# A change to a kernel

A Trainium2 kernel in raw Bass. Each change is traced through the code before it is run; then its result is given, and at the end why.

## The inputs

From the reference program:

~~~python
D_MODEL = 1024
BATCH = 1
SEQ = 512
DEPTH = 1
GRID_W = 64
CTX_LEN = 256
HG_HEADS = 4
HG_DK = 128
HG_DV = 128
HG_KEY = HG_HEADS * HG_DK
HG_VAL = HG_HEADS * HG_DV
HG_CHUNK = 64
ATT_HEADS = 8
ATT_KV_HEADS = 2
ATT_HEAD_DIM = 64
ATT_GROUPS = ATT_HEADS // ATT_KV_HEADS
ATT_Q = ATT_HEADS * ATT_HEAD_DIM
ATT_KV = ATT_KV_HEADS * ATT_HEAD_DIM
Q_BLOCK = 128
ROPE_AXIS_DIM = ATT_HEAD_DIM // 2
ROPE_THETA = 10000.0
N_EXPERTS = 16
EC_CAPACITY_FACTOR = 2
EXPERT_FF = 1024
IN_SPLITS = (HG_KEY, HG_KEY, HG_KEY, HG_VAL, HG_VAL, ATT_Q, ATT_KV, ATT_KV, D_MODEL, D_MODEL)
IN_COLS = 3 * HG_KEY + 2 * HG_VAL + ATT_Q + 2 * ATT_KV + 2 * D_MODEL
N_MOD = 6
NORM_EPS = 1e-6
HEAD_DIM = 64
N_ATTN_HEADS = 8
N_KV_GROUPS = 2
HEADS_PER_GROUP = N_ATTN_HEADS // N_KV_GROUPS
ATTN_WIDTH = N_ATTN_HEADS * HEAD_DIM
CONV_WIDTH = D_MODEL - ATTN_WIDTH
KV_WIDTH = N_KV_GROUPS * HEAD_DIM
N_BRANCH = 3
CMP_BLOCK = 32
CMP_STRIDE = 16
CMP_HIDDEN = 4 * HEAD_DIM
SEL_BLOCK = 64
WINDOW = 512
def setup_inputs(seed=0):
    out = dict(first_inputs(seed))
    for name, value in second_inputs(seed + 1).items():
        if name != "x":
            out[name + "_2"] = value
    return out
def setup_inputs(seed=0):
    import zlib
    import numpy as np
    out = dict(_drawn_inputs(seed))
    spreads = {}
    factors = {'ctx': 4.917,
     'b_mod': 3.23,
     'hg_norm_g': 3.653,
     'q_norm_g': 8.0,
     'k_norm_g': 8.0,
     'g_mix_norm_2': 3.026,
     'g_q_2': 8.0,
     'g_k_2': 8.0,
     'b_cmp1_2': 8.0,
     'b_cmp2_2': 30.916,
     'g_out_2': 4.507,
     'g_ffn_norm_2': 4.195}
    for name, (base, spread) in spreads.items():
        noise = np.random.default_rng([zlib.crc32(name.encode()), seed]).standard_normal(out[name].shape)
        drawn = base * np.exp(spread * noise) if base else spread * noise
        out[name] = __import__('jax').numpy.asarray(drawn.astype(out[name].dtype))
    for name, factor in factors.items():
        out[name] = (out[name] * factor).astype(out[name].dtype)
    return out
~~~

## The kernel

This version passes the check below. Parts that the changes do not touch are left out, as marked.

~~~python
import itertools
from contextlib import ExitStack
import numpy as np
import concourse.bass as bass
from concourse import mybir
F32 = mybir.dt.float32
F32R = mybir.dt.float32r
U8 = mybir.dt.uint8
U32 = mybir.dt.uint32
ALU = mybir.AluOpType
ACT = mybir.ActivationFunctionType
AX = mybir.AxisListType.X
NS = 8
# ... lines 14 to 23 left out
        self.sem, self.n, self.at, self.known, self.total = sem, 0, {}, False, 0
    def up(self, key=None):
        self.n += 1
        if key is not None:
            assert self.at.get(key, self.n) == self.n, key
            self.at[key] = self.n
        return 1
    def also(self, key):
        self.at[key] = self.n
# ... lines 33 to 47 left out
        self.nc, self.at, self.hi = nc, lo, hi
    def take(self, name, shape, dt=F32):
        words = -(-int(np.prod(shape[1:])) * mybir.dt.size(dt) // 4)
        words = -(-words // 8) * 8
        assert self.at + words <= self.hi, (name, self.at + words - self.hi)
        t = self.nc.alloc_sbuf_tensor_at(name, list(shape), dt, offset=BASE + 4 * self.at)
        self.at += words
        return t.ap()
class Ring:
    FIRST = (0, 6, 2, 0, 4, 3)
    ONCE = {7: "gathered", 15: "gathered", 19: "mixed"}
    def __init__(self, tensor, sems, units, more, once):
# ... lines 60 to 62 left out
        self.slots, self.value, self.before, self.free = [], [], [], {}
        at, n, turn, count = 0, 0, 0, [0] * len(self.places)
        holder = [None] * NS + [what for what, _ in more] + [self.ONCE[n] for n in self.ONCE]
        whole, cycle = self.number["gate"], []
        for i, (name, sources, k, width) in enumerate(units):
# ... lines 68 to 77 left out
            else:
                if cycle:
                    at, cycle = (at + turn % (NS + len(more))) % NS, []
                size, top = 1 if k * width <= 2048 else 2, 4 if i < whole else NS
                at = self.FIRST[i] if i < 6 else 0 if at + size > top or i in (6, whole) else at
# ... lines 83 to 85 left out
                at = (at + size) % NS if i > whole else at + size
# ... lines 87 to 97 left out
    def view(self, name):
        i = self.number[name]
        _, _, k, n = self.units[i]
# ... lines 101 to 159 left out
        for _ in range(more):
            next(filler, None)
def program(nc, d, out):
# ... lines 163 to 165 left out
    CONST, KEEP, HT, DYN, END = 16384, 18720, 28448, 34592, 53144
# ... lines 167 to 190 left out
    pT, st = m2.take("pT", [128, 6, 2, 2, 128]), m2.take("st", [128, 2, 6, 2, 2])
# ... lines 192 to 234 left out
    m7 = Area(nc, m6.at, END)
# ... lines 236 to 247 left out
    gat, q2 = m8.take("gat", [128, 4, 24]), m8.take("q2", [128, 4, 512])
# ... lines 249 to 253 left out
    m10 = Area(nc, HT, HT + 2056)
    kT2, slopes = m10.take("kT2", [128, 2, 512]), m10.take("slopes", [128, 8, 128], F32R)
    distR = Area(nc, HT + 4104, DYN).take("distR", [128, 512], F32R)
    m10 = Area(nc, DYN + 5216, END)
# ... lines 258 to 264 stand in the diff
    blkT, hdn = m10.take("blkT", [128, 16, 2, 2, 32]), m10.take("hdn", [128, 2, 256])
    hdk, tA2 = m10.take("hdk", [128, 256]), m10.take("tA2", [128, 128])
    m11 = Area(nc, HT, END)
    hR3, wR3 = m11.take("hR3", [128, 2, 8, 512], F32R), m11.take("wR3", [128, 2, 2, 1024], F32R)
    xR3, tmp = m11.take("xR3", [128, 2, 8, 512], F32R), m11.take("tmp", [128, 4, 512])
# ... lines 270 to 288 left out
    class Banks:
        def __init__(self, lo, hi):
            self.lo, self.hi, self.at = lo, hi, lo
        def take(self, T, key, freed, n=1):
            b = self.lo if self.at + n > self.hi else self.at
            self.at = b + n if b + n < self.hi else self.lo
            for sem_, value in dict.fromkeys(emptied[i] for i in range(b, b + n) if emptied[i]):
                T.wait_ge(sem_, value)
            emptied[b:b + n] = [freed] * n
            where[key] = b, n
            return bank(key)
    def by_eight(row, q):
        return row.rearrange("t (k p) -> t k p", k=8)[:, :, 64 * q:64 * q + 64]
    def bank(key):
        b, n = where.get(key, (0, 2))
        return PS[:, 512 * b:512 * (b + n)]
# ... lines 305 to 312 left out
    W = Ring(ring, [sem(f"w_slot{i}") for i in range(NS + len(more) + len(once))], weight_units(d), more, once)
# ... lines 314 to 322 left out
    pe_mm, act_hi, dve_lo = signal("pe_mm"), signal("act_hi"), signal("dve_lo")
# ... lines 324 to 326 left out
    pe_sel, act_sel, dve_sel = signal("pe_sel"), signal("act_sel"), signal("dve_sel")
# ... lines 328 to 331 left out
    def col_chunks(name, unit, n_tiles, tiles_of_unit, nk=8):
# ... lines 333 to 362 left out
    def parts(wR, chunks, n):
        _, _, ks, cs, _ = chunks[n]
# ... lines 365 to 367 left out
        at = (n + (chunks is not mix_chunks)) % 2
# ... lines 369 to 374 left out
    def pe(T):
# ... lines 376 to 498 left out
        def attention(pool, last):
            T.wait_ge(*act_in["qT", 3])
            def scores(u):
# ... lines 502 to 504 left out
                for g in range(2):
                    gs = slice(64 * g, 64 * g + 64)
# ... lines 507 to 515 left out
            def values(n):
                b = last.take(T, ("v", n), act_att["o", n])
                T.wait_ge(*act_att["pT", n, 1])
                for c in range(6):
                    for g in range(2):
                        mm = T.matmul(b[64 * g:64 * g + 64, 0:256], avs[:, c, 64 * g:64 * g + 64],
                                      pT[:, c, g].rearrange("p j q -> p (j q)"), start=(c == 0), stop=(c == 5))
                mm.then_inc(pe_att.sem, pe_att.up(("v", n)))
# ... lines 524 to 852 left out
        def second():
            pool = Banks(0, 8)
            for n, (key, *_) in enumerate(sec_chunks):
# ... lines 856 to 872 left out
                else:
# ... lines 874 to 879 left out
                    for i in range(4):
                        for k in range(2):
                            for j, (s, t) in enumerate(TERMS):
# ... lines 883 to 888 left out
        def select():
            early, pool, four = Banks(0, 8), Banks(4, 8), Banks(0, 4)
            T.wait_ge(*dve_sec["qn", 1])
            for i in range(4):
                b = early.take(T, ("q2T", i), act_sel["q2T", i])
                for j in range(4):
                    mm = turn(b[:, 128 * j:128 * j + 128], q2[:, i, 128 * j:128 * j + 128])
                mm.then_inc(pe_sel.sem, pe_sel.up(("q2T", i)))
            for v, src in enumerate((ksw, kww)):
# ... lines 898 to 900 left out
                mm.then_inc(pe_sel.sem, pe_sel.up(("k2T", v)))
            b = early.take(T, "vc2", act_sel["rinv"])
            for k in range(4):
                T.wait_ge(*act_sel["vc2", k])
                T.matmul(b, ones, sq[:, k % 2, :], start=(k == 0), stop=(k == 3)) \
                    .then_inc(pe_sel.sem, pe_sel.up(("vc2", k)))
# ... lines 907 to 914 left out
            mm.then_inc(pe_sel.sem, pe_sel.up("hdk"))
            for v in range(2):
                W.free["cmp", v] = pe_sel["hdk"]
            T.wait_ge(*act_sel["k2T", 1])
# ... lines 919 to 934 stand in the diff
                T.wait_ge(*act_sel["hdk"])
                for hh in range(2):
                    mm = turn(b[:, 128 * hh:128 * hh + 128], hdk[:, 128 * hh:128 * hh + 128])
                mm.then_inc(pe_sel.sem, pe_sel.up("hdn"))
            def compress2():
                T.wait_ge(*act_sel["hdn"])
                for v in range(2):
# ... lines 942 to 946 left out
                    mm.then_inc(pe_sel.sem, pe_sel.up(("kc", v)))
            def compress3():
                b = pool.take(T, "kcT", act_sel["kcT"])
                T.wait_ge(*dve_sel["kcn"])
                turn(b[:, 0:32], kcm[:, 0, :], 32).then_inc(pe_sel.sem, pe_sel.up("kcT"))
            def c_scores(i):
                T.wait_ge(*act_sel["kcT"])
                b = pool.take(T, ("cs", i), dve_sel["cs", i], 2)
                for j in range(4):
                    for g in range(2):
                        gs = slice(64 * g, 64 * g + 64)
                        mm = T.matmul(b[:, 512 * g + 32 * j:512 * g + 32 * j + 32], q2T[gs, j, 128 * i:128 * i + 128],
                                      kcT[gs, :], start=True, stop=True)
                mm.then_inc(pe_sel.sem, pe_sel.up(("cs", i)))
            def c_turn(i):
                b = pool.take(T, ("cpT", i), dve_sel["cpT", i], 2)
                T.wait_ge(*dve_sel["cp", i])
                for h in range(8):
# ... lines 965 to 975 stand in the diff
                i = sel_steps[m][0]
                b = pool.take(T, ("o2", i), dve_sel["mx", i])
                T.wait_ge(*dve_sel["cpT", i])
                for g in range(2):
                    gs = slice(64 * g, 64 * g + 64)
                    T.matmul(b[gs, :], kcm[:, 1, gs], cpT[:, 4 * g:4 * g + 4, :].rearrange("p j q -> p (j q)"),
                             start=True, stop=False)
                for v, vt in enumerate((ksw, kww)):
                    T.wait_ge(*act_sel["pT", m - 1 + v, 1 - v])
                    if v:
                        T.wait_ge(*dve_sel["pT", m, 1])
                    for c in range(i + 1):
                        for g in range(2):
                            mm = T.matmul(b[64 * g:64 * g + 64, :], vt[:, c, 128 + 64 * g:192 + 64 * g],
                                          pT2[v][:, c, g].rearrange("p j q -> p (j q)"), start=False,
                                          stop=(v == 1 and c == i))
                mm.then_inc(pe_sel.sem, pe_sel.up(("o", i)))
            def square2(i):
# ... lines 994 to 997 left out
                mm.then_inc(pe_sel.sem, pe_sel.up(("tot", i)))
# ... lines 999 to 1002 left out
        def ffn():
# ... lines 1004 to 1006 left out
            for n, (key, *_) in enumerate(ffn_chunks):
# ... lines 1008 to 1060 left out
        first, gates, levels, rest = Banks(0, 4), Banks(0, 2), Banks(2, 4), Banks(4, 8)
# ... lines 1062 to 1070 left out
        for _ in zero:
            pass
        both = attention(rest, levels)
        for q in range(3):
            weave([combine(levels, q), prepare(gates, q + 1), modulation(gates, *MODS[q])] +
                  ([head_norms()] if q == 2 else []), both, FILL[q])
        for _ in both:
            pass
        ahead = gate_tiles(rest)
        weave([combine(levels, 3), modulation(gates, *MODS[3])], ahead, (2,))
        for _ in ahead:
# ... lines 1082 to 1092 left out
    def attention_order(scores, scale, turn_p, values):
        for n in range(18):
            if n < 16:
                scores(2 * n)
            if n % 2 and n > 1:
                values(n - 2)
# ... lines 1099 to 1102 left out
                turn_p(n - 1, 0)
            yield
            if 1 <= n < 17:
                turn_p(n - 1, 1)
# ... lines 1107 to 1130 stand in the diff
        for i, (t, name, k) in enumerate(((0, "c", 8), (0, "c_ctx", 8), (0, "norm1_g", 8), (0, "norm2_g", 8),
                                          (0, "final_norm_g", 8), (0, "g_mix_norm_2", 8), (0, "g_out_2", 8),
                                          (0, "g_ffn_norm_2", 8), (0, "b_mod", 48), (0, "hg_norm_g", 4),
                                          (1, "hg_lb_logits", 16), (1, "conv_w_2", 12), (1, "b_cmp1_2", 4),
                                          (1, "pe_cmp_2", 32))):
            src = d[name].rearrange("(r p) -> r p", p=128)
            if first <= i < first + n and name == "g_out_2":
                E.dma_start(rows[at[t]:at[t] + 4, t, :].rearrange("j (g e) -> j g e", g=2),
                            d[name][0:512].rearrange("(g j e) -> j g e", g=2, e=64)).then_inc(done, 16)
                E.dma_start(rows[at[t] + 4:at[t] + 8, t, :], src[4:8]).then_inc(done, 16)
            elif first <= i < first + n:
                E.dma_start(rows[at[t]:at[t] + k, t, :], src).then_inc(done, 16)
            at[t] += k
    def act(A):
        def copy_hi(wR, chunks, n):
            key, unit, ks, cs, _ = chunks[n]
# ... lines 1147 to 1149 left out
            A.copy(parts(wR, chunks, n)[0], W.view(unit)[:, ks, cs]).then_inc(act_hi.sem, act_hi.up(key))
        def inverse_root(to, src, scale, s, key, bias=None):
            A.activation(to, src, ACT.Ln, bias=eps if bias is None else bias, scale=scale).then_inc(s.sem, s.up())
            A.wait_ge(*s.last)
            A.activation(to, to, ACT.Exp, scale=-0.5).then_inc(s.sem, s.up(key))
        def setup():
# ... lines 1156 to 1158 left out
            def squares(tiles, arrived):
                A.wait_ge(arrived, 16)
                for i in tiles:
                    if s.n:
                        A.wait_ge(*s.last)
                    A.activation(sqj, xt[:, i, :], ACT.Square, accum_out=ss[:, i:i + 1]).then_inc(s.sem, s.up(("ss", i)))
# ... lines 1165 to 1167 left out
            def tokens(k):
# ... lines 1169 to 1172 left out
                A.copy(hSt[:, k - 1, :], hT[:, k - 1, 256:768]).then_inc(s.sem, s.up(("hi", k - 1)))
                A.wait_ge(*act_in["hx", k])
                A.copy(hSt[:, k, :], hT[:, k, 256:768]).then_inc(s.sem, s.up(("hi", k)))
# ... lines 1176 to 1189 left out
            A.activation(lbt[:, 1:3, :], lbt[:, 1:3, :], ACT.Exp).then_inc(s.sem, s.up("lb"))
# ... lines 1191 to 1201 left out
        def qkv():
# ... lines 1203 to 1207 left out
            for i in range(4):
                A.wait_ge(*pe_in["aq", i])
                A.copy(aq[:, i, :], bank(("aq", i))).then_inc(s.sem, s.up(("aq", i)))
# ... lines 1211 to 1213 left out
            for i in range(6):
                A.wait_ge(*pe_in["akv", i])
                A.copy(akv[:, i, :], bank(("akv", i))[:, 0:128]).then_inc(s.sem, s.up(("ak", i)))
                A.copy(avs[:, i, :], bank(("akv", i))[:, 128:256]).then_inc(s.sem, s.up(("av", i)))
            copy_hi(wS, first_chunks, 7)
            root("k", 12)
        def turn_keys():
            for i in range(6):
                A.wait_ge(*pe_in["kT", i])
                A.copy(kT[:, 128 * i:128 * i + 128], bank(("kT", i))[:, 0:128]).then_inc(act_in.sem, act_in.up(("kT", i)))
# ... lines 1224 to 1227 left out
        def attention():
            s = act_att
            def scores(u):
# ... lines 1231 to 1234 left out
                for g in range(2):
                    c = A.activation(pb[n % 2][:, g, 384 * kh:384 * kh + 384], bank(("s", u))[:, 512 * g:512 * g + 384], ACT.Exp,
                                     bias=st[:, n % 2, 0, kh, g:g + 1], accum_out=st[:, n % 2, 1, kh, g:g + 1])
                c.then_inc(s.sem, s.up(("e", u)))
            def scale(n):
                A.wait_ge(*dve_att["gap", n])
                A.activation(st[:, n % 2, 3], st[:, n % 2, 3], ACT.Exp).then_inc(s.sem, s.up(("gap", n)))
            def turn_p(n, g):
# ... lines 1243 to 1245 left out
                A.copy(pT[:, :, g, n % 2, :], bank(("t", n, g))[:, 0:768].rearrange("p (c q) -> p c q", q=128)) \
                    .then_inc(s.sem, s.up(("pT", n, g)))
            def values(n):
                i, j = divmod(n, 4)
                A.wait_ge(*pe_att["v", n])
                A.copy(oattT[:, j - 1:j + 1, 128 * i:128 * i + 128],
                       bank(("v", n))[:, 0:256].rearrange("p (j q) -> p j q", j=2)).then_inc(s.sem, s.up(("o", n)))
            yield from attention_order(scores, scale, turn_p, values)
        def mod_rows(j):
            A.wait_ge(*pe_mod["product", j])
            A.wait_ge(*pe_mod["turned", j - 1])
            A.copy(mrow, bank(("mod", j))).then_inc(act_mod.sem, act_mod.up(("row", j)))
        def modulation(wait, js):
# ... lines 1259 to 1265 left out
        def prepare(q):
# ... lines 1267 to 1269 left out
            def gates(h):
# ... lines 1271 to 1276 left out
                for to, sc in ((LF, 1.0), (KK, -1.0)):
                    A.activation(to[:, h, 256:768], b[:, 0:512], ACT.Sigmoid, scale=sc).then_inc(s.sem, s.up())
                    c = A.activation(to[:, h, 0:256], b[:, 512:768], ACT.Sigmoid, scale=sc)
                    c.then_inc(s.sem, s.up(("f", q, h) if to is KK else None))
                if q == 0:
                    copy_hi(wS, first_chunks, 8 + h)
            def query(h):
                if r == 0:
                    A.wait_ge(*pe_scan["q", q, h])
                    A.copy(qhs[hp][:, h, :], bank(("q", q, h))).then_inc(s.sem, s.up(("q", q, h)))
# ... lines 1287 to 1315 left out
            if r == 0:
                A.wait_ge(*dve_scan["l6", q])
                A.activation(LF, LF, ACT.Exp).then_inc(s.sem, s.up(("lf", q)))
# ... lines 1319 to 1362 left out
        def mix():
# ... lines 1364 to 1380 left out
            def after(key):
                if key[0] == "mg":
                    branch_gate(*key[1:])
                elif key[0] == "wb":
                    br, t = key[1:]
                    if br and t >= 5:
                        A.wait_ge(*pe_mm[("mg", 1, 7), 0])
                        for k in (range(5), (5,), (6, 7))[t - 5]:
                            A.wait_ge(*dve_mix["u", 8 + k])
                            A.copy(hR1(0, k), uT[:, k, :]).then_inc(s.sem, s.up(("uR", k)))
                    if br and 1 <= t < 5:
                        for k in (2 * t - 2, 2 * t - 1):
                            A.wait_ge(*pe_mix["xT", k])
                            A.copy(xT[:, k, :], bank(("xT", k))).then_inc(s.sem, s.up(("xT", k)))
# ... lines 1395 to 1397 left out
                    if br == 0 and t == 7:
# ... lines 1399 to 1402 left out
                        for k in range(4):
                            A.copy(aR[0][:, k], oattT[:, k, :]).then_inc(s.sem, s.up(("a2", k)))
# ... lines 1405 to 1441 left out
        def router():
# ... lines 1443 to 1449 left out
            A.activation(lgt, lgt, ACT.Exp).then_inc(s.sem, s.up("lg"))
# ... lines 1451 to 1459 left out
            A.copy(gr, gv[:, ::-1]).then_inc(s.sem, s.up("gr"))
# ... lines 1461 to 1498 left out
        def second():
            s = act_sec
            def after(key):
# ... lines 1502 to 1506 left out
                if key[0] in ("kv", "q", "kw") and key[1] == 6:
# ... lines 1508 to 1520 left out
                    for i in range(4):
# ... lines 1522 to 1525 left out
                        elif key[0] == "q":
                            c = A.activation(q2[:, i, :].rearrange("p (j g e) -> p g j e", g=2, e=64),
                                             b[:, 0:512].rearrange("p (g j e) -> p g j e", g=2, e=64), ACT.Copy, scale=sc)
                        else:
                            A.activation(kww[:, i, :], b[:, 0:256], ACT.Copy, scale=sc).then_inc(s.sem, s.up())
                            c = A.activation(gat[:, i, :], b[:, 256:280], ACT.Sigmoid, scale=sc)
                        c.then_inc(s.sem, s.up((key[0], i)))
            A.wait_ge(*pe_moe["sums", 1])
            for n in range(1, len(sec_chunks) + 1):
                if n < len(sec_chunks):
                    copy_hi(wR2, sec_chunks, n)
                if n == 2:
                    A.wait_ge(*dve_sec["rm"])
                    A.activation(rinv, bank(("sum2", 0))[:, 0:512], ACT.Ln, bias=eps, scale=1.0 / (32 * 1024)) \
# ... lines 1540 to 1543 left out
                    A.activation(cN, cN, ACT.Exp, scale=-0.5).then_inc(s.sem, s.up("cN"))
                    A.activation(rinv, rinv, ACT.Exp, scale=-0.5).then_inc(s.sem, s.up("rinv"))
                after(sec_chunks[n - 1][0])
        def select():
# ... lines 1548 to 1550 left out
            for i in range(4):
                A.wait_ge(*pe_sel["q2T", i])
                A.copy(q2T[:, :, 128 * i:128 * i + 128], bank(("q2T", i)).rearrange("p (j q) -> p j q", j=4)) \
                    .then_inc(s.sem, s.up(("q2T", i)))
            for v in range(2):
                A.wait_ge(*pe_sel["k2T", v])
                A.copy(kT2[:, v, :], bank(("k2T", v))).then_inc(s.sem, s.up(("k2T", v)))
            for k in range(4):
                if k >= 2:
                    A.wait_ge(*pe_sel["vc2", k - 2])
                A.activation(sq[:, k % 2, :], vc[:, k, :], ACT.Square).then_inc(s.sem, s.up(("vc2", k)))
            A.wait_ge(s_k2, 64)
            A.copy(distR, dist).then_inc(s.sem, s.up("dist"))
            A.wait_ge(*pe_sel["vc2", 3])
            inverse_root(rinv, bank("vc2")[:, 0:512], 1.0 / 512, s, "rinv")
# ... lines 1566 to 1578 stand in the diff
                for hh in range(2):
                    for v in range(2):
                        o = 128 * hh + 64 * v
                        c = A.activation(hdn[:, hh, 64 * v:64 * v + 64], bank("hdn")[:, o:o + 64], ACT.Gelu_apprx_tanh,
                                         bias=colB[:, 28 + 2 * v + hh:29 + 2 * v + hh])
# ... lines 1584 to 1587 left out
            def compress3():
                A.wait_ge(*pe_sel["kcT"])
                A.copy(kcT, bank("kcT")[:, 0:32]).then_inc(s.sem, s.up("kcT"))
            def c_exp(i):
# ... lines 1592 to 1605 stand in the diff
                if i < 2:
                    A.wait_ge(*pe_sel["tot", i + 2])
                A.activation(sq[:, i % 2, :], bank(("o2", i)), ACT.Square).then_inc(s.sem, s.up(("sqa", i)))
            def square2(i):
                if i == 0:
                    A.wait_ge(*pe_sel["tot", 0])
# ... lines 1612 to 1622 stand in the diff
                    A.wait_ge(*dve_sel["tot", 1])
                    A.activation(rinv[:, 128:512], rinv[:, 128:512], ACT.Ln).then_inc(s.sem, s.up())
                    A.wait_ge(*s.last)
                    A.activation(rinv[:, 128:512], rinv[:, 128:512], ACT.Exp, scale=-0.5).then_inc(s.sem, s.up("rinv1"))
            def conv_hi(ks):
                for k in ks:
                    A.copy(hR3[:, 0, k - 4], mixT[:, k, :]).then_inc(act_ffn.sem, act_ffn.up(("mR", k)))
            select_order(scores, compress1, compress2, compress3, lambda i: None, c_exp, lambda i: None, lambda i: None,
                         lambda i: None, drain, turn2, values2, square2)
        def ffn():
            s = act_ffn
            for n in range(len(ffn_chunks) + 1):
                if 0 < n < len(ffn_chunks):
                    copy_hi(wR3, ffn_chunks, n)
                if n == 0:
                    A.wait_ge(*dve_sel["n2"])
                    for k in range(4):
                        A.copy(hR3[:, 0, k + 4], mixT[:, k, :]).then_inc(s.sem, s.up(("mR", k)))
                    continue
                key = ffn_chunks[n - 1][0]
                if key[0] == "wo2":
# ... lines 1644 to 1650 left out
                    if t == 7:
                        A.wait_ge(*dve_ffn["mR", 7])
                        for i in range(4):
                            for q in range(2):
# ... lines 1655 to 1658 left out
                                A.copy(xo[:, i, q, :], bank(("xo", i, q))).then_inc(s.sem, s.up(("xo", i, q)))
                elif key[0] == "up":
# ... lines 1661 to 1666 left out
                    A.copy(uR[:, r % 2, 0, j], tmp[:, j, :]).then_inc(s.sem, s.up(("uR", r, j)))
        setup()
        qkv()
        def head_norms():
            for h in range(2):
# ... lines 1672 to 1676 left out
                A.activation(dg, dg, ACT.Exp, scale=-0.5).then_inc(act_scan.sem, act_scan.up(("hn", h)))
# ... lines 1678 to 1681 left out
        def tokens(ks):
            for k in ks:
                A.copy(hR1(0, k), hT[:, k, 256:768]).then_inc(act_mix.sem, act_mix.up(("hR", k)))
# ... lines 1685 to 1719 left out
        for _ in zero:
# ... lines 1721 to 1725 left out
        for _ in both:
# ... lines 1727 to 1735 left out
    def dve(V):
# ... lines 1737 to 1761 left out
        def setup():
# ... lines 1763 to 1785 left out
            def scale(a, z):
                V.wait_ge(*act_in["rms", a])
                V.reciprocal(ss[:, a:z], ss[:, a:z]).then_inc(s.sem, s.up())
                V.wait_ge(*s.last)
                for i in range(a, z):
                    V.tensor_scalar(xt[:, i, :], xt[:, i, :], ss[:, i:i + 1], None, ALU.mult) \
                        .then_inc(s.sem, s.up(("xn", i)))
# ... lines 1793 to 1842 left out
        def head_norm(s, src, nt, nh, gain, scale, t, r, name, act, P=128):
# ... lines 1844 to 1924 left out
            def scale(n):
                neg, total, low, gap, part, r = (st[:, n % 2, x] for x in range(6))
                V.wait_ge(*dve_att["max", 2 * n + 1])
                V.tensor_tensor(low[:, 0, :], neg[:, 0, :], neg[:, 1, :], ALU.min).then_inc(s.sem, s.up())
                V.wait_ge(*s.last)
                V.tensor_tensor(gap, low[:, 0:1, :].broadcast_to([128, 2, 2]), neg, ALU.subtract) \
                    .then_inc(s.sem, s.up(("gap", n)))
                V.wait_ge(*act_att["gap", n])
                V.tensor_tensor(part, gap, total, ALU.mult).then_inc(s.sem, s.up())
                V.wait_ge(*s.last)
                V.tensor_tensor(low[:, 1, :], part[:, 0, :], part[:, 1, :], ALU.add).then_inc(s.sem, s.up())
                V.wait_ge(*s.last)
                V.reciprocal(low[:, 1, :], low[:, 1, :]).then_inc(s.sem, s.up())
                V.wait_ge(*s.last)
                V.tensor_tensor(r, gap, low[:, 1:2, :].broadcast_to([128, 2, 2]), ALU.mult).then_inc(s.sem, s.up())
                V.wait_ge(*s.last)
                for g in range(2):
                    for kh in range(2):
                        p = pb[n % 2][:, g, 384 * kh:384 * kh + 384]
                        V.tensor_scalar(p, p, r[:, kh, g:g + 1], None, ALU.mult).then_inc(s.sem, s.up())
                s.also(("sc", n))
# ... lines 1946 to 2004 left out
        def combine(q):
# ... lines 2006 to 2034 left out
            def scale(l):
                def view(a):
                    return a.rearrange("p h (b u m) -> p h b u m", u=2, m=LEVELS[l])
                xv, kv, qv, yv = (view(a) for a in (Xs[l % 2], KK[:, :, 256:768], qh, Ys[l % 2]))
                a, b = (kv, qv) if r == 0 else (qv, kv)
                V.wait_ge(*act_scan["x", q, l])
                if l >= 2:
                    V.wait_ge(*pe_scan["lv", q, l - 2])
                V.tensor_tensor(yv[:, :, :, 0, :], xv[:, :, :, 0, :], a[:, :, :, 0, :], ALU.mult).then_inc(s.sem, s.up())
                V.tensor_tensor(yv[:, :, :, 1, :], xv[:, :, :, 1, :], b[:, :, :, 1, :], ALU.mult) \
                    .then_inc(s.sem, s.up(("y", q, l)))
            def level(l):
                m = LEVELS[l]
                to = SS.rearrange("p c h (b u m) -> p (c h) b u m", u=2, m=m)[:, :, :, 1 - r, :]
# ... lines 2049 to 2186 left out
        def router():
# ... lines 2188 to 2199 left out
            V.tensor_tensor(lgt, lgt, rinvc.unsqueeze(2).broadcast_to([128, 4, 16]), ALU.mult).then_inc(s.sem, s.up())
            V.wait_ge(*s.last)
            V.tensor_tensor(lgt, lgt, crow.unsqueeze(1).broadcast_to([128, 4, 16]), ALU.add).then_inc(s.sem, s.up())
            V.wait_ge(*s.last)
            V.tensor_reduce(lst[:, 0, :], lgt, AX, ALU.max).then_inc(s.sem, s.up())
# ... lines 2205 to 2208 left out
            V.tensor_reduce(lst[:, 1, :], lgt, AX, ALU.add).then_inc(s.sem, s.up())
            V.wait_ge(*s.last)
            V.reciprocal(lst[:, 2, :], lst[:, 1, :]).then_inc(s.sem, s.up())
# ... lines 2212 to 2352 left out
        def select():
# ... lines 2354 to 2357 left out
            for v in range(2):
                for g in range(2):
                    source = shA[:, 2 * v + g, :].rearrange("p (i l) -> p i l", l=16)
                    for half in range(2):
                        src = source[:, half:half + 31, :].rearrange("p i (l u) -> p l u i", u=2)[:, :, 0, :]
                        pe_ = colB[:, 32 + 16 * v + 8 * half:40 + 16 * v + 8 * half]
                        V.tensor_tensor(blkT[:, 8 * half:8 * half + 8, v, g, 0:31], src,
                                        pe_.unsqueeze(2).broadcast_to([128, 8, 31]), ALU.add).then_inc(s.sem, s.up())
# ... lines 2366 to 2390 stand in the diff
                    V.wait_ge(*pe_sel["kc", v])
                    V.tensor_tensor(kcm[:, v, :].rearrange("p (g e) -> p g e", g=2),
                                    bank(("kc", v))[0:32, 0:128].rearrange("p (g e) -> p g e", g=2),
                                    gb[0:32, 6 + v, :].unsqueeze(1).broadcast_to([32, 2, 64]), ALU.add) \
# ... lines 2395 to 2405 left out
            def c_scores(i):
                V.wait_ge(*pe_sel["cs", i])
                if i < 3:
                    V.wait_ge(*pe_sel["cpT", i + 1])
                V.tensor_tensor(cp.rearrange("p (g j) s -> p g j s", g=2),
# ... lines 2411 to 2413 left out
                V.tensor_reduce(cst[:, 0, :], cp[:, :, 0:31], AX, ALU.max).then_inc(s.sem, s.up())
                V.wait_ge(*s.last)
                V.tensor_tensor(cp, cp, cst[:, 0, :].unsqueeze(2).broadcast_to([128, 8, 32]), ALU.subtract) \
                    .then_inc(s.sem, s.up(("cd", i)))
            def c_norm(i):
                V.wait_ge(*act_sel["ce", i])
                V.tensor_tensor(cp, cp, cmk[:, i, :].unsqueeze(1).broadcast_to([128, 8, 32]), ALU.mult) \
                    .then_inc(s.sem, s.up())
                V.wait_ge(*s.last)
                V.tensor_reduce(cst[:, 1, :], cp[:, :, 0:31], AX, ALU.add).then_inc(s.sem, s.up())
                V.wait_ge(*s.last)
                V.tensor_scalar(cst[:, 1, :], cst[:, 1, :], 1e-30, None, ALU.max).then_inc(s.sem, s.up())
                V.wait_ge(*s.last)
                V.reciprocal(cst[:, 1, :], cst[:, 1, :]).then_inc(s.sem, s.up())
                V.wait_ge(*s.last)
                V.tensor_tensor(cst[:, 2, :], cst[:, 1, :], gat[:, i, 0:24:3], ALU.mult).then_inc(s.sem, s.up())
                V.wait_ge(*s.last)
                V.tensor_tensor(cp, cp, cst[:, 2, :].unsqueeze(2).broadcast_to([128, 8, 32]), ALU.mult) \
                    .then_inc(s.sem, s.up(("cp", i)))
            def c_put(i):
                V.wait_ge(*pe_sel["cpT", i])
                if i < 3:
                    V.wait_ge(*pe_sel["o", i + 1])
# ... lines 2437 to 2452 stand in the diff
                    V.wait_ge(*act_sel["rinv1"])
                    V.tensor_tensor(mixT[:, 0:4, 128:512], mixT[:, 0:4, 128:512],
                                    rinv[:, 128:512].unsqueeze(1).broadcast_to([128, 4, 384]), ALU.mult).then_inc(s.sem, s.up())
                V.wait_ge(*act_sel["sqa", i])
                V.tensor_tensor(mixT[:, 0:4, 128 * i:128 * i + 128],
                                bank(("o2", i))[:, 0:512].rearrange("p (k q) -> p k q", k=4),
                                colA[:, 48:52].unsqueeze(2).broadcast_to([128, 4, 128]), ALU.mult) \
                    .then_inc(s.sem, s.up(("mx", i)))
            def square2(i):
                if i:
                    V.wait_ge(*pe_sel["tot", i])
                    V.tensor_scalar(rinv[:, 128 * i:128 * i + 128], bank(("tot2", i))[:, 0:128], 1.0 / 512, EPS, ALU.mult,
                                    ALU.add).then_inc(s.sem, s.up(("tot", i)))
                else:
                    V.wait_ge(*act_sel["rms2", 0])
                    V.reciprocal(rinv[:, 0:128], rinv[:, 0:128]).then_inc(s.sem, s.up())
                    V.wait_ge(*s.last)
                    V.tensor_tensor(mixT[:, 0:4, 0:128], mixT[:, 0:4, 0:128],
# ... lines 2471 to 2479 stand in the diff
            mix_conv()
            select_order(scores, lambda: None, compress2, lambda: None, c_scores, lambda i: None, c_norm, lambda i: None,
                         c_put, drain, turn2, values2, square2)
# ... lines 2483 to 2576 left out
        for _ in zero:
# ... lines 2578 to 2582 left out
        for _ in both:
# ... lines 2584 to 2592 left out
    def pool(G):
# ... lines 2594 to 2640 left out
        for h in range(8):
            G.tensor_scalar(slopes[:, h, :], ident, float(np.float32(2.0 ** -(h + 1))), None, ALU.mult) \
                .then_inc(pool_sec.sem, pool_sec.up())
        pool_sec.also("slopes")
# ... lines 2645 to 2649 left out
    def sync(S):
        S.dma_start(ident, d["k_ident"]).then_inc(s_ident, 16)
        S.dma_start(xt[:, 2:6, :], d["x"].rearrange("(t p) n -> p t n", p=128)).then_inc(s_x, 16)
        for i in W.order():
            name, sources, _, _ = W.units[i]
# ... lines 2655 to 2660 left out
            for ps, ks, src in sources:
                S.dma_start(W.view(name)[ps, ks, :], src).then_inc(W.ready(name)[0], 16)
        for b in range(8):
            i, q = b // 2, b % 2
# ... lines 2665 to 2671 stand in the diff
    for g in signals.values():
        g.known, g.total, g.n = True, g.n, 0
    emptied[:] = [None] * 8
    pe(nc.tensor)
# ... lines 2676 to 2680 left out
def constants():
# ... lines 2682 to 2685 left out
    for i, h in enumerate(LEVELS):
# ... lines 2687 to 2733 left out
~~~

## The check

Each version is built for the chip and then run in the instruction-level simulator with its race detector on. The run must end, and the outputs must be finite and agree with the reference within bounds. A version can fail by a data race, a semaphore race, a deadlock, NaN or inf, wrong values, a read of memory that it has not written, or a refusal by the build. The simulator fills memory that was never written with NaN and refuses most reads of bytes that still belong to an earlier tile.

## Change 1, to the kernel above

~~~diff
--- before.py
+++ after.py
@@ -258,7 +258,7 @@
     q2T, p2b = m10.take("q2T", [128, 4, 512]), m10.take("p2b", [128, 2, 2, 512])
     pT2 = [m10.take(f"pT2{v}", [128, 4, 2, 4, 128]) for v in range(2)]
     kcm, kcT = m10.take("kcm", [32, 2, 128]), m10.take("kcT", [128, 32])
-    cp, st2, cst = m10.take("cp", [128, 8, 32]), m10.take("st2", [128, 4, 3, 2]), m10.take("cst", [128, 3, 8])
+    cp, st2, cst = m10.take("cp", [128, 8, 32]), m10.take("st2", [128, 4, 3, 8]), m10.take("cst", [128, 3, 8])
     p2 = [q2[:, 0:2, :], q2[:, 2:4, :], p2b[:, 0], p2b[:, 1]]
     cpT = Area(nc, DYN, DYN + 1024).take("cpT", [32, 8, 128])
     m10 = Area(nc, DYN + 9312, END)
@@ -919,16 +919,18 @@
             T.wait_ge(*act_sel["dist"])
             T.wait_ge(*pool_sec["slopes"])
             def scores(m):
-                i, j, v = sel_steps[m]
+                i, js, v = sel_steps[m]
                 nk = 128 * (i + 1)
                 b = four.take(T, ("s2", m), act_sel["e", m], 2)
-                for g in range(2):
-                    gs = slice(64 * g, 64 * g + 64)
-                    T.matmul(b[:, 512 * g:512 * g + nk], q2T[gs, j, 128 * i:128 * i + 128], kT2[gs, v, 0:nk],
-                             start=True, stop=False)
-                for g in range(2):
-                    mm = T.matmul(b[:, 512 * g:512 * g + nk], slopes[:, 4 * g + j, :], distR[:, 512 - nk:512],
-                                  start=False, stop=True)
+                for j in js:
+                    at = nk * (j - js[0])
+                    for g in range(2):
+                        gs = slice(64 * g, 64 * g + 64)
+                        T.matmul(b[:, 512 * g + at:512 * g + at + nk], q2T[gs, j, 128 * i:128 * i + 128], kT2[gs, v, 0:nk],
+                                 start=True, stop=False)
+                    for g in range(2):
+                        mm = T.matmul(b[:, 512 * g + at:512 * g + at + nk], slopes[:, 4 * g + j, :], distR[:, 512 - nk:512],
+                                      start=False, stop=True)
                 mm.then_inc(pe_sel.sem, pe_sel.up(("s", m)))
             def compress1():
                 b = pool.take(T, "hdn", act_sel["hdn"])
@@ -965,11 +967,11 @@
                     mm = turn(b[0:32, 128 * h:128 * h + 128], cp[:, h, :])
                 mm.then_inc(pe_sel.sem, pe_sel.up(("cpT", i)))
             def turn2(m):
-                i, j, v = sel_steps[m]
+                i, js, v = sel_steps[m]
                 T.wait_ge(*dve_sel["sc", m])
                 for g in range(2):
                     b = pool.take(T, ("pT2", m, g), (dve_sel if v * g else act_sel)["pT", m, g])
-                    for c in range(i + 1):
+                    for c in range(len(js) * (i + 1)):
                         mm = turn(b[:, 128 * c:128 * c + 128], p2[m % 4][:, g, 128 * c:128 * c + 128])
                     mm.then_inc(pe_sel.sem, pe_sel.up(("pT", m, g)))
             def values2(m):
@@ -1107,24 +1109,35 @@
             if n < 16:
                 scale(n)
             yield
+    def turned2(m, g):
+        i, js, v = sel_steps[m]
+        to, b = pT2[v][:, 0:i + 1, g, js[0]:js[-1] + 1, :], bank(("pT2", m, g))[:, 0:128 * len(js) * (i + 1)]
+        if len(js) == 1:
+            return to[:, :, 0, :], b.rearrange("p (c q) -> p c q", q=128)
+        if i == 0:
+            return to[:, 0], b.rearrange("p (j q) -> p j q", q=128)
+        return to.rearrange("p c j q -> p j c q"), b.rearrange("p (j c q) -> p j c q", c=i + 1, q=128)
     def select_order(scores, compress1, compress2, compress3, c_scores, c_exp, c_norm, c_turn, c_put, drain, turn2, values2,
                      square2):
-        for m in range(36):
-            if m < 32:
+        pieces = {3: (3, 4, 5, 7, 8), 2: (9, 10, 11, 13, 14), 1: (16, 17, 18, 19, 20), 0: (21, 21, 22, 22, 23)}
+        n_steps = len(sel_steps)
+        ends = list(last_of.values())
+        for m in range(n_steps + 4):
+            if m < n_steps:
                 scores(m)
             if m < 3:
                 (compress1, compress2, compress3)[m]()
-            if m >= 3 and (m - 3) % 8 == 7:
+            if m - 3 in ends:
                 values2(m - 3)
-            if 2 <= m < 34:
+            if 2 <= m < n_steps + 2:
                 turn2(m - 2)
             for n, step in enumerate((c_scores, c_exp, c_norm, c_turn, c_put)):
-                at = (3, 4, 5, 7, 8)[n], (9, 10, 11, 13, 14)[n]
-                if m == at[0] or m >= at[1] and (m - at[1]) % 8 == 0 and m < 32:
-                    step(3 if m == at[0] else 3 - m // 8)
-            if m in (32, 33):
-                drain(m)
-            if m >= 4 and (m - 4) % 8 == 7:
+                for i in range(3, -1, -1):
+                    if pieces[i][n] == m:
+                        step(i)
+            if m in (n_steps, n_steps + 1):
+                drain(m - n_steps)
+            if m - 4 in ends:
                 square2(sel_steps[m - 4][0])
     def load_rows(E, first, n, done):
         at = [0, 0]
@@ -1566,13 +1579,17 @@
             A.wait_ge(*pe_sel["hdk"])
             A.copy(hdk, bank("hdk")[:, 0:256]).then_inc(s.sem, s.up("hdk"))
             def scores(m):
-                nk = 128 * (sel_steps[m][0] + 1)
+                i, js, _ = sel_steps[m]
+                nk = 128 * (i + 1)
                 if m >= 4:
                     A.wait_ge(*pe_sel["pT", m - 4, 1])
                 A.wait_ge(*dve_sel["max", m])
                 for g in range(2):
-                    c = A.activation(p2[m % 4][:, g, 0:nk], bank(("s2", m))[:, 512 * g:512 * g + nk], ACT.Exp,
-                                     bias=st2[:, m % 4, 0, g:g + 1], accum_out=st2[:, m % 4, 1, g:g + 1])
+                    for j in range(len(js)):
+                        x = len(js) * g + j
+                        c = A.activation(p2[m % 4][:, g, nk * j:nk * j + nk],
+                                         bank(("s2", m))[:, 512 * g + nk * j:512 * g + nk * j + nk], ACT.Exp,
+                                         bias=st2[:, m % 4, 0, x:x + 1], accum_out=st2[:, m % 4, 1, x:x + 1])
                 c.then_inc(s.sem, s.up(("e", m)))
             def compress1():
                 A.wait_ge(*pe_sel["hdn"])
@@ -1592,14 +1609,12 @@
                 A.wait_ge(*dve_sel["cd", i])
                 A.activation(cp[:, :, 0:31], cp[:, :, 0:31], ACT.Exp).then_inc(s.sem, s.up(("ce", i)))
             def turn2(m):
-                i, j, v = sel_steps[m]
-                if i < 3 and j + v == 0:
+                i, js, v = sel_steps[m]
+                if i < 3 and js[0] + v == 0:
                     A.wait_ge(*pe_sel["o", i + 1])
                 for g in range(2 - v):
                     A.wait_ge(*pe_sel["pT", m, g])
-                    A.copy(pT2[v][:, 0:i + 1, g, j, :],
-                           bank(("pT2", m, g))[:, 0:128 * i + 128].rearrange("p (c q) -> p c q", q=128)) \
-                        .then_inc(s.sem, s.up(("pT", m, g)))
+                    A.copy(*turned2(m, g)).then_inc(s.sem, s.up(("pT", m, g)))
             def values2(m):
                 i = sel_steps[m][0]
                 A.wait_ge(*pe_sel["o", i])
@@ -1612,11 +1627,11 @@
                     A.activation(rinv[:, 0:128], bank(("tot2", 0))[:, 0:128], ACT.Sqrt, bias=eps, scale=1.0 / 512) \
                         .then_inc(s.sem, s.up(("rms2", 0)))
             def drain(m):
-                if m == 32:
-                    A.wait_ge(*pe_sel["s", 31])
+                if m == 0:
+                    A.wait_ge(*pe_sel["s", len(sel_steps) - 1])
                     A.wait_ge(*dve_sel["conv"])
                     conv_hi((4, 5))
-                    A.wait_ge(*pe_sel["pT", 29, 1])
+                    A.wait_ge(*pe_sel["pT", len(sel_steps) - 3, 1])
                     copy_hi(wR3, ffn_chunks, 0)
                 else:
                     conv_hi((6, 7))
@@ -2366,25 +2381,32 @@
             V.memset(blkT[:, :, :, :, 31:32], 0.0).then_inc(s.sem, s.up("blk"))
             V.wait_ge(s_k2, 64)
             def scores(m):
-                nk = 128 * (sel_steps[m][0] + 1)
+                i, js, _ = sel_steps[m]
+                nk, nj = 128 * (i + 1), len(js)
+                b = bank(("s2", m))
+                b = b.rearrange("p (g x) -> p g x", g=2)[:, :, 0:nk] if nj == 1 else b.rearrange("p (x k) -> p x k", k=nk)
                 V.wait_ge(*pe_sel["s", m])
-                V.tensor_reduce(st2[:, m % 4, 0, :], bank(("s2", m)).rearrange("p (g x) -> p g x", g=2)[:, :, 0:nk], AX,
-                                ALU.max, negate=True).then_inc(s.sem, s.up(("max", m)))
+                V.tensor_reduce(st2[:, m % 4, 0, 0:2 * nj], b, AX, ALU.max, negate=True).then_inc(s.sem, s.up(("max", m)))
                 if m:
                     scale(m - 1)
             def scale(m):
-                i, j, v = sel_steps[m]
-                nk = 128 * (i + 1)
-                r = st2[:, m % 4, 2, :]
+                i, js, v = sel_steps[m]
+                nk, nj = 128 * (i + 1), len(js)
+                r = st2[:, m % 4, 2, 0:2 * nj]
+                gates = gat[:, i, :].rearrange("p (g j b) -> p g j b", g=2, b=3)[:, :, js[0]:js[-1] + 1, 1 + v]
                 V.wait_ge(*act_sel["e", m])
-                V.reciprocal(r, st2[:, m % 4, 1, :]).then_inc(s.sem, s.up())
+                V.reciprocal(r, st2[:, m % 4, 1, 0:2 * nj]).then_inc(s.sem, s.up())
                 V.wait_ge(*s.last)
-                V.tensor_tensor(r, r, gat[:, i, :].rearrange("p (g j b) -> p g j b", g=2, b=3)[:, :, j, 1 + v], ALU.mult) \
+                V.tensor_tensor(r.rearrange("p (g j) -> p g j", g=2), r.rearrange("p (g j) -> p g j", g=2), gates, ALU.mult) \
                     .then_inc(s.sem, s.up())
                 V.wait_ge(*s.last)
-                for g in range(2):
-                    p = p2[m % 4][:, g, 0:nk]
-                    V.tensor_scalar(p, p, r[:, g:g + 1], None, ALU.mult).then_inc(s.sem, s.up())
+                if nj == 1:
+                    for g in range(2):
+                        p = p2[m % 4][:, g, 0:nk]
+                        V.tensor_scalar(p, p, r[:, g:g + 1], None, ALU.mult).then_inc(s.sem, s.up())
+                else:
+                    p = p2[m % 4].rearrange("p g (j k) -> p (g j) k", k=nk)
+                    V.tensor_tensor(p, p, r.unsqueeze(2).broadcast_to([128, 2 * nj, nk]), ALU.mult).then_inc(s.sem, s.up())
                 s.also(("sc", m))
             def compress2():
                 for v in range(2):
@@ -2437,16 +2459,14 @@
                 V.tensor_copy(cpT, bank(("cpT", i))[0:32, :].rearrange("p (h q) -> p h q", h=8)) \
                     .then_inc(s.sem, s.up(("cpT", i)))
             def turn2(m):
-                i, j, v = sel_steps[m]
-                if m == 30:
-                    scale(31)
+                i, js, v = sel_steps[m]
+                if m == len(sel_steps) - 2:
+                    scale(m + 1)
                 if v:
-                    if i < 3 and j == 0:
+                    if i < 3 and js[0] == 0:
                         V.wait_ge(*pe_sel["o", i + 1])
                     V.wait_ge(*pe_sel["pT", m, 1])
-                    V.tensor_copy(pT2[1][:, 0:i + 1, 1, j, :],
-                                  bank(("pT2", m, 1))[:, 0:128 * i + 128].rearrange("p (c q) -> p c q", q=128)) \
-                        .then_inc(s.sem, s.up(("pT", m, 1)))
+                    V.tensor_copy(*turned2(m, 1)).then_inc(s.sem, s.up(("pT", m, 1)))
             def values2(m):
                 i = sel_steps[m][0]
                 if i == 0:
@@ -2471,9 +2491,9 @@
                                     rinv[:, 0:128].unsqueeze(1).broadcast_to([128, 4, 128]), ALU.mult) \
                         .then_inc(s.sem, s.up("n2"))
             def drain(m):
-                if m == 33:
+                if m == 1:
                     sub_lo(wR3, ffn_chunks, 0)
-                for k in (4, 5) if m == 32 else (6, 7):
+                for k in (4, 5) if m == 0 else (6, 7):
                     V.wait_ge(*act_ffn["mR", k])
                     V.tensor_tensor(hR3[:, 1, k - 4], mixT[:, k, :], hR3[:, 0, k - 4].bitcast(F32), ALU.subtract) \
                         .then_inc(dve_ffn.sem, dve_ffn.up(("mR", k)))
@@ -2665,7 +2685,9 @@
             S.wait_ge(*dve_ffn["xo", 7, b])
             S.dma_start(out[128 * i:128 * i + 128, 512 * q:512 * q + 512], xo[:, i, q, :]).then_inc(s_out, 16)
         S.wait_ge(s_out, 16 * 8)
-    sel_steps = [(i, j, v) for i in range(3, -1, -1) for j in range(4) for v in range(2)]
+    sel_steps = [(i, js, v) for i, together in ((3, 1), (2, 1), (1, 2), (0, 4))
+                 for js in (range(j, j + together) for j in range(0, 4, together)) for v in range(2)]
+    last_of = {step[0]: m for m, step in enumerate(sel_steps)}
     quiet = Silent()
     for write in (pe, act, dve, pool, sync):
         write(quiet)
~~~

### Trace

1. Hunks in order.
- `st2` grows from [128,4,3,2] to [128,4,3,8].
- PE `scores` loops over `js`, packing heads inside each of its two banks.
- PE `turn2` turns `len(js)*(i+1)` blocks.
- New `turned2` gives destination and source views. `select_order` gets 22 steps, `pieces` and `ends`.
- ACT `scores`, `turn2` and `drain` change, including the wait `pe_sel["pT", len(sel_steps) - 3, 1]` before `copy_hi(wR3, ffn_chunks, 0)`.
- DVE max, `scale`, `turn2` and `drain` change.
- `sel_steps` becomes (i, range, v), and `last_of` is added.

2. Schedule. i=3 gives steps 0..7, i=2 gives 8..15, i=1 gives 16..19 (two heads each), and i=0 gives 20 and 21 (four heads). So `n_steps` = 22 and `ends` = [7,15,19,21]. `values2` falls at m=10,18,22,24, `square2` at 11,19,23,25, and `turn2` at 2..23. `drain(0)` is at 22 and `drain(1)` at 23. The last compressed pieces, for i=0, are at 21,21,22,22,23. `last_of` is defined before the engine functions are called.

3. Space. From DYN+5216: q2T 2048 and p2b 2048 reach 9312. pT2 2×4096 reaches 17504, kcm 256 and kcT 32 reach 17792, cp reaches 18048, st2 96 and cst 24 reach 18168. END is DYN+18552, so 384 words remain. It fits.

4. PSUM in `scores`. For i=1, nk=256 puts heads at columns 0 and 256. For i=0, nk=128 gives 0, 128, 256, 384. Could a later `start=True` spoil an open group? The Trainium skill's PSUM page says the flag clears the bank's bits, not its data. Head 0 has already had its `stop=True` matmul when head 1 starts, so only finished columns lose their bits. This closes.

5. Views. For nj>1, nk·nj=512, so `b.rearrange("p (x k) -> p x k", k=nk)` covers 1024 columns in order x = nj·g+j, which matches ACT's `x = len(js) * g + j`. `p2[m % 4].rearrange("p g (j k) -> p (g j) k")` is mergeable because each of the four p2 buffers is 1024 contiguous words. The source block order in `turned2` is (j c), as PE writes it, and the destination is permuted to p j c q. The gates slice has shape [128,2,nj], matching r. All of this is in-lane on ACT or DVE, and PSUM is only a source. These close.

6. pT2 reuse. Step 16 is turned at m=18, after `values2(15)` in the same trip, and ACT waits `pe_sel["o", 2]`. Step 20 is turned at m=22, after `values2(19)`, with a wait on `("o",1)`. DVE has the matching wait for v=1. PE `values2` waits ACT's pT of steps m-1 and m, and DVE's pT of m; one engine's earlier increments come first. This closes.

7. Deadlock question: `c_put(0)` is at m=23, after DVE's `turn2(21)`, which waits `pe_sel["pT", 21, 1]`. Could PE's `turn2(21)` need a bank still held by `cpT` 0? `c_turn(0)` at m=22 takes two of banks 4..7, and the next two single takes are step 21's. With cpT at 4-5 they are 6 and 7; at 5-6 they are 7 and 4; at 6-7 they are 4 and 5. None collides. Those banks' earlier holders are released at m=22 or before by DVE `values2(19)` or ACT `turn2(20)`. No cycle.

8. Next cycle question: ACT `drain(1)` at m=23 goes on to wait `dve_sel["tot", 1]`, while `square2(1)` is in the same trip after `drain`. PE's square needs `sqa` 1, made by ACT at m=22. DVE's `drain(1)` needs mR 6 and 7, which ACT issues in `conv_hi((6, 7))` before that wait. DVE then reaches `square2(1)`. ACT's printed `square2` acts only for i=0. This closes.

9. ACT `drain(0)` memory. `conv_hi((4, 5))` writes hR3 words HT..HT+1024, where kT2 lay. The wait on `("s", 21)` covers the last `scores` reader, and `c_scores` does not read kT2. This closes.

10. `copy_hi(wR3, ffn_chunks, 0)` in `drain(0)`. hR3 takes 8192 words from HT, so wR3 is DYN+2048..DYN+6144. `at` = (0+1)%2 = 1. What does the wait before it protect? p2[0] and p2[1] are `q2[:, 0:2, :]` and `q2[:, 2:4, :]`; p2[2] and p2[3] are p2b at DYN+7264..9312, outside wR3. With 32 steps, the last users of the q2 halves were steps 28 and 29, and `("pT", 29, 1)` named exactly the second. The new index is 22-3 = 19, and 19%4 = 3 names p2b instead. The last users of the q2 halves are now 20 (p2[0]) and 21 (p2[1]).

11. Does another wait cover them? ACT at m=22 runs `values2(19)`, `turn2(20)`, `drain(0)`. `turn2(20)` waits `("pT", 20, 0)` and `("pT", 20, 1)`, so p2[0] is finished. Step 21 is not: its exponentials were written to p2[1] at m=21, DVE's `scale(21)` runs inside its `turn2(20)` at m=22, and PE reads p2[1] in `turn2(21)` at m=23. ACT's wait for `("pT", 21, 0)` comes in its own `turn2(21)`, after `drain(0)`. Of step 21, `("s", 21)` orders only the score matmuls. Step 21 fills all 1024 words of p2[1], since nj=4 and nk=128.

12. Overlap. The take of q2 follows gat, but its base and `parts` are left out. The next area begins at DYN+5216 = 5·1024+96 words, and 96 is gat's size. That fits gat and q2 lying below it, with q2 ending at 5216 if they come last. p2[1] would then be DYN+4192..5216, and a slot-major wR3 has hi slot 1 at DYN+4096..5120, on top of it. The old guard, aimed at p2[1]'s last reader, points the same way. The overlap is strongly indicated, not printed.

13. Other late accesses. DVE's `sub_lo` in `drain(1)` can reach q2T, but DVE has already waited `("cs", 0)`, the scores, and `("pT", 21, 1)`. `sq` reuse keeps its waits on tot 3 and tot 2. cpT 0 waits for `("o", 1)`. These close.

14. Weighing. The only surviving fault is ACT's write of the first FFN weight chunk into p2[1], while DVE's scaling and PE's transposes of step 21 are still to come with nothing ordering them. It depends on the hidden placement, but the lag of three steps no longer matches the modulo-4 buffers that the guard protected. The forecast is a data race in SBUF; altered probabilities would be the consequence if it went unseen.

Verdict before the run: it fails with a data race (chance of passing: 17 in 100).

### Result

The version failed with a data race.

~~~text
RaceCondition: Single-core race (core 0)
READ(q2_153) without proper synchronization with prior op WRITE(wR3_179) which is Activation instruction #745, but this READ is only synchronized with Activation instructions through #740.
Prior Instruction I-9665 : ACT TensorCopy wait:S[w_slot4]>=304 out=[dt.float32r@wR3_179_set+2048:[[4096, 128], [1, 1024]]] in=[dt.float32@ring_49_set+8192:[[16384, 128], [512, 8], [1, 128]]]  update:S[act_hi]++1
Current Instruction I-12188 : DVE TensorTensor wait:S[dve_sel]>=172 out=[dt.float32@q2_153_set+1024:[[2048, 128], [1, 1024]]] in=[dt.float32@q2_153_set+1024:[[2048, 128], [1, 1024]], dt.float32@st2_171_set+40:[[96, 128], [1, 8], [0, 128]]] op=AluOpType.mult  update:S[dve_sel]++1
~~~

## Trying a fix

Step 11 found it: ACT's `wR3` write at `+2048` (hi slot 1) comes before DVE's multiply of `q2` at `+1024`, which is `p2[1]`. `st2` at `+40` = 24 + 16 is buffer 1's `r` row, so the multiply is step 21's, unguarded by `("pT", 19, 1)`.

~~~diff
--- before.py
+++ after.py
@@ -1632,5 +1632,5 @@
                     A.wait_ge(*dve_sel["conv"])
                     conv_hi((4, 5))
-                    A.wait_ge(*pe_sel["pT", len(sel_steps) - 3, 1])
+                    A.wait_ge(*pe_sel["pT", len(sel_steps) - 1, 1])
                     copy_hi(wR3, ffn_chunks, 0)
                 else:
~~~

`("pT", 21, 1)` follows both transposes of step 21, and PE starts those only after `("sc", 21)`, so both halves of `q2` are finished. The new risk is a cycle, since ACT now waits at m=22 for PE's m=23. PE and DVE need only ACT's m=21 exponentials, `sqa` 1 and `turn2(20)`, all issued before `drain(0)`; banks 4 to 7 agree. A later hidden fault remains possible. Chance of passing: 88 in 100.

The patched version passed the check.

The run confirms that the later wait closes the race and makes no cycle; it was not run on a chip. The patch cures: step 21's last transpose frees the bytes. It gives up the overlap of ACT's weight copy with step 21's scaling and transposes. The try's "need only" is too narrow: PE's `values2(19)`, before `turn2(21)`, also needs ACT's copies of `("pT", 18, 1)` and `("pT", 19, 0)`, issued at m=20 and m=21. No other printed lag needs mending.

## Why change 1 failed

The rule comes from the code and the message: a write over another tensor's bytes must be ordered after their last access. Before the change, the wait on step 29's second transpose protected these bytes, because that step was the last user of its buffer. A chip would likely be harmed (not run): the Trainium skill's architecture page calls unsynchronised access to one memory a real hazard, since engines are independent, so weights could replace probabilities.

The trace in hindsight. The forecast was right. Steps 10 and 11 decided it. Step 12 rested on left-out lines for q2's base and the layout of `parts`; the message settles the overlap and the slot, which is DYN+4096 to DYN+5120. Step 7's bank numbers and step 8's cycle check hold on recount. Step 7's list of releases is false in one case: with cpT at 4-5, bank 7 was last held by `("cs", 0)`, which DVE's `c_scores(0)` frees at m=21, and neither release that the step names frees it. Its conclusion stands. The patched version keeps the order of steps, aims one ACT wait at a later step and passes, which bears out that neither place deadlocks.

To carry over. When steps are merged or renumbered, recompute which rotating buffer each literal wait index names: a guard "three steps from the end" holds by itself only while the last user of the bytes being overwritten is that step or one that finishes before it.
